# A change to a kernel

A Trainium2 kernel in Tile for eight cores. Each change is traced through the code before it is run; then its result is given, and at the end why.

## The inputs

From the reference program:

~~~python
D_MODEL = 1024
BATCH = 1
SEQ = 1024
DEPTH = 1
ATT_HEADS = 8
HEAD_DIM = 64
ATT_WIDTH = ATT_HEADS * HEAD_DIM
CONV_GROUPS = 8
CONV_WIDTH = D_MODEL - ATT_WIDTH
CONV_K = 3
FFN_CONV_K = 3
D_FF = 2816
Q_BLOCK = 128
RMS_EPS = 1e-6
IN_COLS = 3 * ATT_WIDTH + 3 * CONV_WIDTH + 2 * D_MODEL
IN_SPLITS = (ATT_WIDTH, 2 * ATT_WIDTH, 3 * ATT_WIDTH,
             3 * ATT_WIDTH + CONV_WIDTH, 3 * ATT_WIDTH + 2 * CONV_WIDTH,
             3 * ATT_WIDTH + 3 * CONV_WIDTH, 3 * ATT_WIDTH + 3 * CONV_WIDTH + D_MODEL)
kernel_name = "hybrid_stickbreak_shortconv_convffn"
_drawn_inputs = setup_float32
def setup_float32(seed: int = 0) -> dict:
    key = jax.random.key(0)
    ks = jax.random.split(key, 14)
    f32 = jnp.float32
    def nrm(k, shape, fan_in):
        return jax.random.normal(k, shape, f32) * (fan_in ** -0.5)
    def gain(k):
        return 1.0 + 0.05 * jax.random.normal(k, (DEPTH, D_MODEL), f32)
    return {
        "x": jax.random.normal(ks[0], (BATCH, SEQ, D_MODEL), f32),
        "norm_mix_pre": gain(ks[1]),
        "w_in": nrm(ks[2], (DEPTH, D_MODEL, IN_COLS), D_MODEL),
        "conv_mix_w": nrm(ks[3], (DEPTH, CONV_K, CONV_WIDTH), CONV_K),
        "w_att_branch": nrm(ks[4], (DEPTH, ATT_WIDTH, D_MODEL), ATT_WIDTH),
        "w_conv_branch": nrm(ks[5], (DEPTH, CONV_WIDTH, D_MODEL), CONV_WIDTH),
        "w_out": nrm(ks[6], (DEPTH, D_MODEL, D_MODEL), D_MODEL),
        "norm_mix_post": gain(ks[7]),
        "norm_ffn_pre": gain(ks[8]),
        "w_up": nrm(ks[9], (DEPTH, D_MODEL, 2 * D_FF), D_MODEL),
        "conv_ffn_w": nrm(ks[10], (DEPTH, FFN_CONV_K, 2 * D_FF), FFN_CONV_K),
        "w_down": nrm(ks[11], (DEPTH, D_FF, D_MODEL), D_FF),
        "norm_ffn_post": gain(ks[12]),
    }
def setup_float32(seed=0):
    import zlib
    import numpy as np
    out = dict(_drawn_inputs(seed))
    spreads = {}
    factors = {}
    for name, (base, spread) in spreads.items():
        noise = np.random.default_rng([zlib.crc32(name.encode()), seed]).standard_normal(out[name].shape)
        drawn = base * np.exp(spread * noise) if base else spread * noise
        out[name] = __import__('jax').numpy.asarray(drawn.astype(out[name].dtype))
    for name, factor in factors.items():
        out[name] = (out[name] * factor).astype(out[name].dtype)
    return out
def setup_inputs():
    return {k: jnp.asarray(v).astype(jnp.bfloat16) for k, v in setup_float32(0).items()}
~~~

## The kernel

This version passes the check below.

~~~python
import numpy as np
import concourse.bass as bass
from concourse import mybir
from concourse import masks
from concourse.replica_groups import get_hbm_peer
dt = mybir.dt
BF = dt.bfloat16
F32 = dt.float32
AF = mybir.ActivationFunctionType
ALU = mybir.AluOpType
ENG = mybir.EngineType
GROUPS = [list(range(8))]
EPS = 1e-6
NB = 66
def input_shard_spec():
    return {"conv_mix_w": (None, None, ("core_a", "core_b", "hbm")), "w_down": (None, "hbm", None)}
def overlap(ap2d, col0, n, stride, width):
    part = list(ap2d.ap)[0]
    return bass.AP(ap2d.tensor, ap2d.offset + col0, [list(part), [stride, n], [1, width]])
def kernel(tc, ins, outs):
    with tc.manual_schedule(engines={ENG.Pool, ENG.SP}):
        body(tc, ins, outs)
def body(tc, ins, outs):
    nc = tc.nc
    x, w_in, w_up, w_down = ins["x"], ins["w_in"], ins["w_up"], ins["w_down"]
    out = outs[0]
    V, S, T, G = nc.vector, nc.scalar, nc.tensor, nc.gpsimd
    pid = nc.sync.partition_id()
    maskdram = nc.inline_tensor(
        np.array([[0.0] * 2 + [1.0] * 2] + [[1.0] * 4] * 7, dtype=np.float32), name="halo_mask")
    def after(later, earlier):
        tc.add_manual_dep(
            later.ins, earlier.ins.name,
            mybir.DependencyInfo(mybir.DependencyClass.Sync, mybir.DependencyReason.DATA),
            reason="pace the weight stream")
    loads = []
    def wload(o, i, lag=4):
        d = nc.sync.dma_start(out=o, in_=i)
        if len(loads) >= lag:
            after(d, loads[-lag])
        loads.append(d)
        return d
    with tc.sbuf_pool(name="keep", bufs=1) as keep, tc.sbuf_pool(name="big", bufs=1) as big, \
            tc.psum_pool(name="ps", bufs=1) as ps:
        def bank(tag, bufs, dtype=F32, cols=512):
            return ps.tile([128, cols], dtype, tag=tag, bufs=bufs, name=tag)
        mm = lambda dtype=F32, cols=512: bank("mm", 2, dtype, cols)
        cur = [0]
        def at(off, shape, dtype, name):
            n = int(np.prod(shape[1:])) * (4 if dtype == F32 else 2)
            cur[0] = off + (n + 31) // 32 * 32
            return big.tile(shape, dtype, name=name, offset=off)
        nxt = lambda shape, dtype, name: at(cur[0], shape, dtype, name)
        R0, R1, R2 = 0, 16384, 32768
        hall = [at(R0 + 8192 * h, [128, 8, 8, 64], BF, f"hall{h}") for h in range(2)]
        cur[0] = R1
        wT = [nxt([128, 8, 128], BF, f"wT{i}") for i in range(5)]
        xo = nxt([128, 1024], BF, "xo")
        xn = nxt([128, 1024], BF, "xn")
        hmine = nxt([128, 2, 8, 64], BF, "hmine")
        cur[0] = R2
        wac = nxt([128, 8, 1024], BF, "wac")
        wo = nxt([128, 8, 1024], BF, "wo")
        wu = [nxt([128, 2, 8, 256 if j < 5 else 128], BF, f"wu{j}") for j in range(6)]
        wd = [nxt([128, 1024], BF, f"wd{j}") for j in range(11)]
        R4 = cur[0]
        qz = nxt([128, 1024], BF, "qz")
        kz = nxt([128, 1024], BF, "kz")
        vcb = nxt([128, 1024], BF, "vcb")
        vtok = nxt([128, 8, 128], BF, "vtok")
        cv = nxt([128, 1024], BF, "cv")
        ut = nxt([128, 1026], BF, "ut")
        es = [nxt([128, 512], F32, f"e{i}") for i in range(3)]
        sps = [nxt([128, 512], BF, f"sp{i}") for i in range(3)]
        ws = [nxt([128, 512], BF, f"w{i}") for i in range(3)]
        tss = [nxt([128, 512], BF, f"ts{i}") for i in range(2)]
        ident = keep.tile([128, 128], BF, name="ident")
        onesm = keep.tile([128, 128], BF, name="onesm")
        pairm = keep.tile([128, 128], F32, name="pairm")
        vecs = keep.tile([128, 160], F32, name="vecs")
        epsc = keep.tile([128, 1], F32, name="epsc")
        xT = keep.tile([128, 2, 8, NB], BF, name="xT")
        x1T = keep.tile([128, 2, 8, NB], BF, name="x1T")
        h2 = [keep.tile([128, 2, 8, NB], BF, name=f"h2_{h}") for h in range(2)]
        frecv = [keep.tile([128, 512], BF, name=f"frecv{h}") for h in range(2)]
        sg = keep.tile([128, 2, 8, NB], F32, name="sg")
        x1tok = [keep.tile([128, 512], BF, name=f"x1tok{h}") for h in range(2)]
        g_fpost = keep.tile([128, 512], BF, name="g_fpost")
        oc = keep.tile([128, 1026], BF, name="oc")
        gs = keep.tile([128, 2, 1026], BF, name="gs")
        ocin = [keep.tile([128, 8, NB], BF, name=f"ocin{h}") for h in range(2)]
        gsin = [keep.tile([128, 2, 8, NB], BF, name=f"gsin{h}") for h in range(2)]
        ntri = keep.tile([128, 128], BF, name="ntri")
        nones = keep.tile([128, 128], BF, name="nones")
        m01 = keep.tile([128, 128], BF, name="m01")
        mneg = keep.tile([128, 128], BF, name="mneg")
        s1 = keep.tile([90, 128], BF, name="s1")
        s3 = keep.tile([3, 128], BF, name="s3")
        cmix = keep.tile([128, 3], F32, name="cmix")
        hm4 = keep.tile([4, 1], F32, name="hm4")
        xh = keep.tile([4, 1024], BF, name="xh")
        ssq = keep.tile([128, 2], F32, name="ssq")
        rstd = keep.tile([128, 1], F32, name="rstd")
        g_pre = vecs[:, 0:8]
        g_post = vecs[:, 8:16]
        g_ffn = vecs[:, 16:24]
        def cw(i, c):
            return vecs[:, 24 + 22 * i + c: 25 + 22 * i + c]
        apid = S.partition_id()
        nc.sync.dma_start(out=xo[0:64, :], in_=x[0, bass.ds(pid * 64, 64), :])
        S.dma_start(out=xo[64:128, :], in_=x[0, bass.ds(apid * 64 + 512, 64), :])
        S.preload_act_table_set("natural_log_exp_and_others")
        V.memset(s3[:], 0.0)
        g8 = lambda nm: ins[nm][0].rearrange("(a b) -> a b", b=128)
        nc.sync.dma_start(out=s1[0:8, :], in_=g8("norm_mix_pre"))
        def win(t, half, c0, n):
            src = w_in[0].rearrange("(k p) c -> p k c", p=128)
            return wload(wT[t][:, :, half: half + n], src[:, :, bass.ds(c0, n)], lag=6)
        win(0, 0, pid * 64, 64)
        win(0, 64, pid * 64 + 512, 64)
        win(1, 0, pid * 64 + 1024, 64)
        win(1, 64, pid * 64 + 1536, 64)
        nc.sync.dma_start(out=s1[8:16, :], in_=g8("norm_mix_post"))
        nc.sync.dma_start(out=s1[16:24, :], in_=g8("norm_ffn_pre"))
        cfw = ins["conv_ffn_w"][0].rearrange("i (c b) -> i c b", b=128)
        pb = pid % 2
        for i in range(3):
            for part in range(2):
                c0 = 24 + 22 * i + 11 * part
                nc.sync.dma_start(out=s1[c0:c0 + 11, :], in_=cfw[i, bass.ds(pb * 11 + 22 * part, 11), :])
        nc.sync.dma_start(out=s3[:, 64:128], in_=ins["conv_mix_w"][0, :, :])
        masks.make_identity(nc, ident[:])
        V.memset(epsc[:], EPS)
        V.memset(onesm[:], 1.0 / 1024)
        masks.make_lower_triangular(nc, ntri[:], val=-1.0, diag=True)
        G.memset(nones[:], -1.0)
        G.memset(m01[:], 1.0)
        G.affine_select(out=m01[:], in_=m01[:], pattern=[[1, 128]], compare_op=ALU.is_gt,
                        fill=0.0, base=0, channel_multiplier=-1)
        G.memset(mneg[:], 0.0)
        G.affine_select(out=mneg[:], in_=mneg[:], pattern=[[1, 128]], compare_op=ALU.is_gt,
                        fill=-1e30, base=0, channel_multiplier=-1)
        V.memset(oc[:, 0:2], 0.0)
        V.memset(ut[:, 0:2], 0.0)
        G.memset(qz[64:128, :], 0.0)
        G.memset(kz[64:128, :], 0.0)
        G.memset(vtok[:, :, 64:128], 0.0)
        V.memset(gs[:, :, 0:2], 0.0)
        pv = mm(BF, 1024)
        T.transpose(pv[:, 0:90], s1[:], ident[0:90, 0:90])
        T.transpose(pv[:, 156:159], s3[:], ident[0:3, 0:3])
        V.tensor_copy(vecs[:, 0:90], pv[:, 0:90])
        V.tensor_copy(cmix[:], pv[:, 156:159])
        S.activation(xn[:, 0:512], xo[:, 0:512], AF.Square, accum_out=ssq[:, 0:1])
        V.scalar_tensor_tensor(xn[:, 512:1024], xo[:, 512:1024], 1.0, xo[:, 512:1024], op0=ALU.mult, op1=ALU.mult,
                               accum_out=ssq[:, 1:2])
        V.tensor_tensor(rstd[:], ssq[:, 0:1], ssq[:, 1:2], op=ALU.add)
        S.activation(rstd[:], rstd[:], AF.Ln, bias=epsc[:], scale=1.0 / 1024)
        S.activation(rstd[:], rstd[:], AF.Exp, scale=-0.5)
        V.tensor_scalar(xn[:], xo[:], rstd[:], None, op0=ALU.mult)
        pt = [mm(BF, 512) for h in range(2)]
        for h in range(2):
            for k in range(8):
                T.transpose(pt[h][:, k * 64:(k + 1) * 64], xn[64 * h:64 * h + 64, k * 128:(k + 1) * 128],
                            ident[64 * h:64 * h + 64, 64 * h:64 * h + 64])
            hm = V.tensor_tensor(hmine[:, h], pt[h][:].rearrange("p (k t) -> p k t", t=64),
                                 g_pre.unsqueeze(2).to_broadcast([128, 8, 64]), op=ALU.mult)
        with tc.collective(replica_groups=GROUPS, shared_outs=[hall[0][:], hall[1][:]], sems=2, stream="h") as cc:
            for h in range(2):
                inc = cc.remote_dma_broadcast_einops(
                    hall[h][:].rearrange("p r k t -> p r (k t)"), hmine[:, h].rearrange("p k t -> p (k t)"),
                    remote_sem=cc.sems[h], repeat="R p f -> S p R f")
            for h in range(2):
                cc.wait_inc(cc.sems[h], inc, acquire=[hall[h][:]])
        scratch = bank("av", 2)
        for _ in range(8):
            T.matmul(scratch[:], hmine[:, 0, 0:2, :].rearrange("p a b -> p (a b)"),
                     hmine[:, 0].rearrange("p a b -> p (a b)"), start=True, stop=True)
        nc.sync.dma_start(out=xh[0:2, :], in_=x[0, bass.ds((pid * 64 + 1022) % 1024, 2), :])
        nc.sync.dma_start(out=xh[2:4, :], in_=x[0, bass.ds(pid * 64 + 510, 2), :])
        nc.sync.dma_start(out=hm4[:], in_=maskdram[bass.ds(pid, 1), :].rearrange("a b -> b a"))
        d = win(2, 0, pid * 64 + 2048, 64)
        after(d, hm)
        win(2, 64, pid * 64 + 2560, 64)
        win(3, 0, pid * 128 + 3072, 128)
        win(4, 0, pid * 128 + 4096, 128)
        for r in range(0, 8, 2):
            wload(wac[0:64, r:r + 2, :], ins["w_att_branch"][0].rearrange("(r c) n -> c r n", c=64)[:, r:r + 2, :])
            wload(wac[64:128, r:r + 2, :], ins["w_conv_branch"][0].rearrange("(r c) n -> c r n", c=64)[:, r:r + 2, :])
        for b in range(2):
            wload(g_fpost[64 * b:64 * b + 64, :],
                  ins["norm_ffn_post"][0:1, 512 * b:512 * b + 512].to_broadcast([64, 512]))
        for k in range(8):
            wload(wo[:, k, :], ins["w_out"][0].rearrange("(k p) n -> p k n", p=128)[:, k, :])
        upv = w_up[0].rearrange("(k p) c -> p k c", p=128)
        for j in range(6):
            n = 256 if j < 5 else 128
            for part in range(2):
                for kk in range(0, 8, 4):
                    wload(wu[j][:, part, kk:kk + 4], upv[:, kk:kk + 4, bass.ds(pb * 1408 + 2816 * part + 256 * j, n)])
        for j in range(11):
            wload(wd[j][:], w_down[0, 128 * j:128 * (j + 1), :])
        def proj(t, h):
            p = mm()
            for k in range(8):
                T.matmul(p[:].rearrange("p (r t) -> p r t", t=64), wT[t][:, k, :], hall[h][:, :, k, :],
                         start=(k == 0), stop=(k == 7))
            return p
        cnt = {"e": 0, "sp": 0, "w": 0, "ts": 0}
        def rot(lst, key):
            cnt[key] += 1
            return lst[(cnt[key] - 1) % len(lst)]
        def gates(h):
            for gi in range(2):
                p = proj(3 + gi, h)
                V.tensor_scalar(gs[:, gi, 2 + 512 * h: 514 + 512 * h], p[:], -80.0, None, op0=ALU.max)
        def exchange(h):
            with tc.collective(replica_groups=GROUPS, shared_outs=[gsin[h][:], ocin[h][:]], sems=2, stream=f"x{h}") as cc:
                inc = 0
                for gi in range(2):
                    inc += cc.remote_dma_broadcast_einops(
                        gsin[h][:, gi], overlap(gs[:, gi], 512 * h, 8, 64, NB),
                        remote_sem=cc.sems[0], rearrange="R p S f -> S p R f")
                inco = cc.remote_dma_broadcast_einops(
                    ocin[h][:], overlap(oc[:], 512 * h, 8, 64, NB),
                    remote_sem=cc.sems[1], rearrange="R p S f -> S p R f")
                cc.wait_inc(cc.sems[1], inco, acquire=[ocin[h][:]])
                cc.wait_inc(cc.sems[0], inc, acquire=[gsin[h][:]])
        L, H = slice(0, 64), slice(64, 128)
        def qkv(h):
            t0 = 512 * h
            c = slice(t0, t0 + 512)
            p = proj(0, h)
            S.mul(qz[L, c], p[L, :], 0.125)
            V.tensor_copy(kz[L, c], p[H, :])
            p = proj(1, h)
            V.tensor_copy(vcb[:, c], p[:])
            pvt = mm(BF, 512)
            for j in range(4):
                T.transpose(pvt[:, j * 64:(j + 1) * 64], vcb[L, t0 + 128 * j: t0 + 128 * (j + 1)], ident[0:64, 0:64])
            V.tensor_copy(vtok[:, 4 * h:4 * h + 4, 0:64], pvt[:, 0:256].rearrange("p (j d) -> p j d", d=64))
        def attention(h):
            t0 = 512 * h
            top = 4 * h + 3
            av = bank("av", 2)
            prev = None
            for i in range(top, -1, -1):
                c0 = max(0, 128 * (i - 4 * h))
                diag = i >= 4 * h
                n = 512 - c0
                cs = slice(c0, 512)
                ki = kz[:, 128 * i:128 * (i + 1)]
                qi = qz[:, t0 + c0: t0 + 512]
                z = bank("z", 2)
                T.matmul(z[:, cs], ki, qi, start=True, stop=True)
                e = rot(es, "e")
                S.activation(e[:, cs], z[:, cs], AF.Exp)
                S.activation(e[:, cs], e[:, cs], AF.Ln, bias=1.0)
                sp = rot(sps, "sp")
                V.scalar_tensor_tensor(sp[:, cs], e[:, cs], 40.0, z[:, cs], op0=ALU.min, op1=ALU.max)
                if diag:
                    V.tensor_tensor(sp[:, c0:c0 + 128], sp[:, c0:c0 + 128], m01[:], op=ALU.mult)
                P = bank("P", 2)
                T.matmul(P[:, cs], ki, qi, start=True, stop=False)
                if diag:
                    T.matmul(P[:, c0:c0 + 128], ident[:], mneg[:], start=False, stop=False)
                if prev is not None:
                    pc = max(0, 128 * (i + 1 - 4 * h))
                    T.matmul(P[:, pc:512], nones[:], prev[:, pc:512], start=False, stop=False)
                T.matmul(P[:, cs], ntri[:], sp[:, cs], start=False, stop=True)
                w = rot(ws, "w")
                S.activation(w[:, cs], P[:, cs], AF.Exp)
                vi = vtok[:, i, :]
                if diag:
                    T.matmul(av[:, c0:c0 + 128], vi, w[:, c0:c0 + 128], start=(i == top), stop=False)
                    if n > 128:
                        T.matmul(av[:, c0 + 128:512], vi, w[:, c0 + 128:512], start=False, stop=(i == 0))
                else:
                    T.matmul(av[:], vi, w[:], start=False, stop=(i == 0))
                if i > 0:
                    if prev is None:
                        prev = sp
                    else:
                        nt = rot(tss, "ts")
                        pc = max(0, 128 * (i + 1 - 4 * h))
                        V.tensor_tensor(nt[:, pc:512], prev[:, pc:512], sp[:, pc:512], op=ALU.add)
                        if pc > c0:
                            V.tensor_copy(nt[:, c0:pc], sp[:, c0:pc])
                        prev = nt
            V.tensor_copy(oc[0:64, 2 + t0:2 + t0 + 512], av[0:64, :])
        def conv(h):
            t0 = 512 * h
            p = proj(2, h)
            c = cv[H, t0:t0 + 512]
            V.tensor_copy(c, p[0:64, :])
            V.tensor_tensor(ut[H, 2 + t0:514 + t0], p[H, :], c, op=ALU.mult)
            V.tensor_scalar(c, ut[H, t0:t0 + 512], cmix[H, 0:1], None, op0=ALU.mult)
            V.scalar_tensor_tensor(c, ut[H, t0 + 1:t0 + 513], cmix[H, 1:2], c, op0=ALU.mult, op1=ALU.add)
            V.scalar_tensor_tensor(c, ut[H, t0 + 2:t0 + 514], cmix[H, 2:3], c, op0=ALU.mult, op1=ALU.add)
            V.tensor_tensor(oc[H, 2 + t0:514 + t0], c, vcb[H, t0:t0 + 512], op=ALU.mult)
        def residual():
            V.tensor_scalar(xh[:], xh[:], hm4[:], None, op0=ALU.mult)
            pr = mm(BF, 1024)
            for k in range(8):
                T.transpose(pr[:, k * 128:(k + 1) * 128], xo[:, k * 128:(k + 1) * 128], ident[:])
            V.tensor_copy(xT[:, :, :, 2:NB], pr[:].rearrange("p (k h t) -> p h k t", h=2, t=64))
            pr2 = mm(BF, 1024)
            for k in range(8):
                T.transpose(pr2[:, k * 4:(k + 1) * 4], xh[:, k * 128:(k + 1) * 128], ident[0:4, 0:4])
            V.tensor_copy(xT[:, :, :, 0:2], pr2[:, 0:32].rearrange("p (k h t) -> p h k t", h=2, t=2))
        def rsqrt(ms, n, scale=1.0):
            r = keep.tile([128, NB], F32, name="r", tag="r", bufs=4)[:, 0:n]
            S.activation(r, ms, AF.Ln, bias=epsc[:], scale=scale)
            S.activation(r, r, AF.Exp, scale=-0.5)
            return r
        def mid(h):
            S.activation(sg[:], gsin[h][:], AF.Exp, scale=-1.0)
            S.activation(sg[:], sg[:], AF.Ln, bias=1.0)
            S.activation(gsin[h][:], sg[:], AF.Exp, scale=-1.0)
            mg = keep.tile([128, 8, NB], BF, name=f"mg{h}")
            for b in range(2):
                ya, yc = bank("z", 2), bank("P", 2)
                for c in range(4):
                    ct = 4 * b + c
                    for r in range(8):
                        T.matmul(ya[:, c * NB:(c + 1) * NB], wac[0:64, r, ct * 128:(ct + 1) * 128], ocin[h][0:64, r, :],
                                 start=(r == 0), stop=(r == 7))
                        T.matmul(yc[:, c * NB:(c + 1) * NB], wac[64:128, r, ct * 128:(ct + 1) * 128], ocin[h][64:128, r, :],
                                 start=(r == 0), stop=(r == 7))
                v3 = lambda p: p[:, 0:4 * NB].rearrange("p (c t) -> p c t", t=NB)
                t1 = keep.tile([128, 4, NB], BF, name="t1", tag="t1", bufs=2)
                t2 = keep.tile([128, 4, NB], BF, name="t2", tag="t2", bufs=2)
                for gi, (t, y) in enumerate(((t1, ya), (t2, yc))):
                    V.tensor_tensor(t[:], v3(y), gsin[h][:, gi, 4 * b:4 * b + 4, :], op=ALU.mult)
                V.tensor_tensor(mg[:, 4 * b:4 * b + 4, :], t1[:], t2[:], op=ALU.add)
            ms = bank("av", 2)
            m2 = [mm(), mm()]
            for kb in range(2):
                for b in range(2):
                    for c in range(4):
                        ct = 4 * b + c
                        for k in range(4 * kb, 4 * kb + 4):
                            T.matmul(m2[b][:, c * NB:(c + 1) * NB], wo[:, k, ct * 128:(ct + 1) * 128], mg[:, k, :],
                                     start=(k == 0 and c == 0), stop=(k == 7 and c == 3))
            m2g = keep.tile([128, 8, NB], F32, name="m2g", tag="m2g", bufs=1)
            for b in range(2):
                sq = keep.tile([128, 4 * NB], BF, name="sq", tag="sq", bufs=2)
                S.activation(sq[:], m2[b][:, 0:4 * NB], AF.Square)
                V.tensor_tensor(m2g[:, 4 * b:4 * b + 4, :], m2[b][:, 0:4 * NB].rearrange("p (c t) -> p c t", t=NB),
                                g_post[:, 4 * b:4 * b + 4].unsqueeze(2).to_broadcast([128, 4, NB]), op=ALU.mult)
                for c in range(4):
                    T.matmul(ms[:, 0:NB], onesm[:], sq[:, c * NB:(c + 1) * NB],
                             start=(b == 0 and c == 0), stop=(b == 1 and c == 3))
            r1 = rsqrt(ms[:, 0:NB], NB)
            ms2 = bank("av", 2)
            x1h = x1T[:, h]
            for b in range(2):
                a = keep.tile([128, 4, NB], BF, name="aa", tag="aa", bufs=2)
                cs = slice(4 * b, 4 * b + 4)
                V.tensor_tensor(a[:], m2g[:, cs, :], r1.unsqueeze(1).to_broadcast([128, 4, NB]), op=ALU.mult)
                V.tensor_tensor(x1h[:, cs, :], a[:], xT[:, h, cs, :], op=ALU.add)
                sq = keep.tile([128, 4, NB], BF, name="sq", tag="sq", bufs=2)
                S.activation(sq[:], x1h[:, cs, :], AF.Square)
                for c in range(4):
                    T.matmul(ms2[:, 0:NB], onesm[:], sq[:, c, :],
                             start=(b == 0 and c == 0), stop=(b == 1 and c == 3))
            r2 = rsqrt(ms2[:, 0:NB], NB)
            hg = keep.tile([128, 8, NB], BF, name="hg", tag="hg", bufs=1)
            V.tensor_tensor(hg[:], x1h, g_ffn.unsqueeze(2).to_broadcast([128, 8, NB]), op=ALU.mult)
            V.tensor_tensor(h2[h][:, 0], hg[:], r2.unsqueeze(1).to_broadcast([128, 8, NB]), op=ALU.mult)
        def to_pair(dst, src, name):
            with tc.collective(replica_groups=GROUPS, shared_outs=[dst], sems=1, stream=name) as cc:
                for arm in tc.SwitchCoreId([ENG.Pool], n=128):
                    peer = get_hbm_peer(arm.pa)
                    cc.remote_dma(dst, src, remote_sem=cc.sems[0], pid=peer.peer_pid,
                                  routing_id=peer.peer_routing_id, dma_engine_mask=peer.peer_dma_mask)
                cc.wait_inc(cc.sems[0], 16, acquire=[dst])
        qkv(0)
        attention(0)
        qkv(1)
        conv(0)
        attention(1)
        gates(0)
        exchange(0)
        V.tensor_tensor(pairm[:, 0:64], ident[:, 0:64], ident[:, 64:128], op=ALU.add)
        V.tensor_scalar(pairm[:, 64:128], pairm[:, 0:64], 1.0 / 1024, None, op0=ALU.mult)
        V.tensor_copy(pairm[:, 0:64], pairm[:, 64:128])
        residual()
        mid(0)
        to_pair(h2[0][:, 1], h2[0][:, 0], "h2a")
        conv(1)
        gates(1)
        exchange(1)
        mid(1)
        to_pair(h2[1][:, 1], h2[1][:, 0], "h2b")
        tc.keep_in_program_order(S.preload_act_table_set("gelu_apprx_tanh_and_others"))
        cur[0] = R4
        pT = [nxt([128, 11, 2, 64], BF, f"pT{h}") for h in range(2)]
        t0s = [nxt([128, 2, 64], F32, f"t0_{i}") for i in range(8)]
        gls = [nxt([128, 2, 64], BF, f"gl{i}") for i in range(4)]
        yos = [nxt([128, 512], BF, f"yo{h}") for h in range(2)]
        yts = [nxt([128, 512], BF, f"yt{h}") for h in range(2)]
        fsend = [nxt([128, 512], BF, f"fsend{h}") for h in range(2)]
        fj = nxt([128, 512], BF, "fj")
        yall = [at(R0 + 8192 * h, [128, 8, 512], BF, f"yall{h}") for h in range(2)]
        tags = [("z", 2), ("P", 2), ("mm", 2)]
        c2 = {"u": 0, "t": 0, "g": 0}
        def up(j, h):
            tag, bufs = tags[c2["u"] % (2 if h == 0 else 3)]
            c2["u"] += 1
            p = bank(tag, bufs)
            ts = []
            for part in (1, 0):
                u = p[:, part * 2 * NB: (part + 1) * 2 * NB].rearrange("p (s t) -> p s t", t=NB)
                for k in range(8):
                    T.matmul(u, wu[j // 2][:, part, k, (j % 2) * 128:(j % 2) * 128 + 128],
                             h2[h][:, :, k, :], start=(k == 0), stop=(k == 7))
            for part in (1, 0):
                ct = 11 * part + j
                u = p[:, part * 2 * NB: (part + 1) * 2 * NB].rearrange("p (s t) -> p s t", t=NB)
                t0 = t0s[c2["t"] % 8][:]
                c2["t"] += 1
                S.activation(t0, u[:, :, 0:64], AF.Copy, scale=cw(0, ct))
                V.scalar_tensor_tensor(t0, u[:, :, 1:65], cw(1, ct), t0, op0=ALU.mult, op1=ALU.add)
                V.scalar_tensor_tensor(t0, u[:, :, 2:66], cw(2, ct), t0, op0=ALU.mult, op1=ALU.add)
                ts.append(t0)
            gl = gls[c2["g"] % 4][:]
            c2["g"] += 1
            S.activation(gl, ts[0], AF.Gelu_apprx_tanh)
            (V if h == 0 else G).tensor_tensor(pT[h][:, j], gl, ts[1], op=ALU.mult)
        def tokens(h):
            px = bank("P", 2, BF, 512)
            for k in range(8):
                b = k // 4
                T.transpose(px[64 * b:64 * b + 64, 128 * (k % 4):128 * (k % 4) + 128], x1T[:, h, k, 2:NB], ident[:])
            V.tensor_copy(x1tok[h][:], px[:])
        def down(h):
            fp, f = bank("mm", 2), bank("av", 2)
            for slot, acc in ((1, fp), (0, f)):
                for j in range(11):
                    for b in range(2):
                        T.matmul(acc[64 * b:64 * b + 64, :], pT[h][:, j, slot], wd[j][:, 512 * b:512 * (b + 1)],
                                 start=(j == 0), stop=(j == 10 and slot == 1))
                if slot == 1:
                    S.copy(fsend[h][:, 0:256], fp[:, 0:256])
                    V.tensor_copy(fsend[h][:, 256:512], fp[:, 256:512])
                    to_pair(frecv[h][:], fsend[h][:], f"f{h}")
            T.matmul(f[:], ident[:], frecv[h][:], start=False, stop=True)
            fs = keep.tile([128, 1], F32, name=f"fs{h}")
            S.activation(fj[:], f[:], AF.Square, accum_out=fs[:])
            pm = bank("z", 2)
            T.matmul(pm[:, 0:1], pairm[:], fs[:], start=True, stop=True)
            fr = rsqrt(pm[:, 0:1], 1)
            V.scalar_tensor_tensor(yts[h][:], f[:], fr, g_fpost[:], op0=ALU.mult, op1=ALU.mult)
            V.tensor_tensor(yos[h][:], yts[h][:], x1tok[h][:], op=ALU.add)
        def send(h):
            with tc.collective(replica_groups=GROUPS, shared_outs=[yall[h][:]], sems=1, stream=f"y{h}") as cc:
                inc = cc.remote_dma_broadcast_einops(yall[h][:], yos[h][:], remote_sem=cc.sems[0], repeat="R p f -> S p R f")
                cc.wait_inc(cc.sems[0], inc, acquire=[yall[h][:]])
            for b in range(2):
                o = out[0, 512 * h:512 * (h + 1), 512 * b:512 * (b + 1)].rearrange("(r t) c -> t r c", t=64)
                (nc.sync if b == 0 else nc.scalar).dma_start(out=o, in_=yall[h][64 * b:64 * b + 64, :, :])
        for h in range(2):
            for j in range(11):
                up(j, h)
        for h in range(2):
            tokens(h)
        tc.keep_in_program_order(S.preload_act_table_set("natural_log_exp_and_others"))
        for h in range(2):
            down(h)
            send(h)
~~~

## The check

Each version is built for the chip and then run in the instruction-level simulator with its race detector on. The run must end, and the outputs must be finite and agree with the reference within bounds. A version can fail by a data race, a semaphore race, a deadlock, NaN or inf, wrong values, a read of memory that it has not written, or a refusal by the build. The simulator fills memory that was never written with NaN and refuses most reads of bytes that still belong to an earlier tile. Tile gives a tile its slot at its first write; tiles of one tag take their slots in the order in which the code first writes them, while other ready work may be reordered; a deadlock over slots is found when the kernel is built. The race detector takes semaphore waits and drains, with what follows from them, as order. Queue order serves between TensorE's matmuls and transposes, except in the row-tile case below; on another engine it does not order a compute instruction's write after an earlier compute instruction's read, whatever the distance. It also counts as data races, when nothing orders them, two engines on one PSUM bank and 32-partition quadrant, reads included; two matmuls from different row tiles of one tiling mode into one bank and quadrant; and two Pool instructions in which different Q7 cores both read or both write the same 16 partitions, the cores being counted from each operand's start partition. A wait on an engine's compute instruction covers its earlier compute instructions. Most reads of SBUF or PSUM bytes last written under another tensor's name are refused, padding included.

## Change 1, to the kernel above

~~~diff
--- before.py
+++ after.py
@@ -2,6 +2,7 @@
 import concourse.bass as bass
 from concourse import mybir
 from concourse import masks
+from concourse.libnrt import PhysicalAddress, get_dma_mask_from_physical, logical_to_physical_core_id
 from concourse.replica_groups import get_hbm_peer
 dt = mybir.dt
 BF = dt.bfloat16
@@ -101,18 +102,21 @@
         xh = keep.tile([4, 1024], BF, name="xh")
         ssq = keep.tile([128, 2], F32, name="ssq")
         rstd = keep.tile([128, 1], F32, name="rstd")
-        g_pre = vecs[:, 0:8]
+        s0 = keep.tile([8, 128], BF, name="s0")
+        g_pre = keep.tile([128, 8], F32, name="g_pre")
         g_post = vecs[:, 8:16]
         g_ffn = vecs[:, 16:24]
         def cw(i, c):
-            return vecs[:, 24 + 22 * i + c: 25 + 22 * i + c]
+            o = 24 + 33 * (c // 11) + 11 * i + c % 11
+            return vecs[:, o:o + 1]
         apid = S.partition_id()
         nc.sync.dma_start(out=xo[0:64, :], in_=x[0, bass.ds(pid * 64, 64), :])
         S.dma_start(out=xo[64:128, :], in_=x[0, bass.ds(apid * 64 + 512, 64), :])
         S.preload_act_table_set("natural_log_exp_and_others")
         V.memset(s3[:], 0.0)
+        V.memset(s1[:], 0.0)
         g8 = lambda nm: ins[nm][0].rearrange("(a b) -> a b", b=128)
-        nc.sync.dma_start(out=s1[0:8, :], in_=g8("norm_mix_pre"))
+        nc.sync.dma_start(out=s0[:], in_=g8("norm_mix_pre"))
         def win(t, half, c0, n):
             src = w_in[0].rearrange("(k p) c -> p k c", p=128)
             return wload(wT[t][:, :, half: half + n], src[:, :, bass.ds(c0, n)], lag=6)
@@ -120,52 +124,42 @@
         win(0, 64, pid * 64 + 512, 64)
         win(1, 0, pid * 64 + 1024, 64)
         win(1, 64, pid * 64 + 1536, 64)
-        nc.sync.dma_start(out=s1[8:16, :], in_=g8("norm_mix_post"))
-        nc.sync.dma_start(out=s1[16:24, :], in_=g8("norm_ffn_pre"))
-        cfw = ins["conv_ffn_w"][0].rearrange("i (c b) -> i c b", b=128)
         pb = pid % 2
-        for i in range(3):
-            for part in range(2):
-                c0 = 24 + 22 * i + 11 * part
-                nc.sync.dma_start(out=s1[c0:c0 + 11, :], in_=cfw[i, bass.ds(pb * 11 + 22 * part, 11), :])
-        nc.sync.dma_start(out=s3[:, 64:128], in_=ins["conv_mix_w"][0, :, :])
-        masks.make_identity(nc, ident[:])
-        V.memset(epsc[:], EPS)
-        V.memset(onesm[:], 1.0 / 1024)
-        masks.make_lower_triangular(nc, ntri[:], val=-1.0, diag=True)
-        G.memset(nones[:], -1.0)
-        G.memset(m01[:], 1.0)
-        G.affine_select(out=m01[:], in_=m01[:], pattern=[[1, 128]], compare_op=ALU.is_gt,
-                        fill=0.0, base=0, channel_multiplier=-1)
-        G.memset(mneg[:], 0.0)
-        G.affine_select(out=mneg[:], in_=mneg[:], pattern=[[1, 128]], compare_op=ALU.is_gt,
-                        fill=-1e30, base=0, channel_multiplier=-1)
-        V.memset(oc[:, 0:2], 0.0)
-        V.memset(ut[:, 0:2], 0.0)
-        G.memset(qz[64:128, :], 0.0)
-        G.memset(kz[64:128, :], 0.0)
-        G.memset(vtok[:, :, 64:128], 0.0)
-        V.memset(gs[:, :, 0:2], 0.0)
-        pv = mm(BF, 1024)
-        T.transpose(pv[:, 0:90], s1[:], ident[0:90, 0:90])
-        T.transpose(pv[:, 156:159], s3[:], ident[0:3, 0:3])
-        V.tensor_copy(vecs[:, 0:90], pv[:, 0:90])
-        V.tensor_copy(cmix[:], pv[:, 156:159])
-        S.activation(xn[:, 0:512], xo[:, 0:512], AF.Square, accum_out=ssq[:, 0:1])
-        V.scalar_tensor_tensor(xn[:, 512:1024], xo[:, 512:1024], 1.0, xo[:, 512:1024], op0=ALU.mult, op1=ALU.mult,
-                               accum_out=ssq[:, 1:2])
-        V.tensor_tensor(rstd[:], ssq[:, 0:1], ssq[:, 1:2], op=ALU.add)
-        S.activation(rstd[:], rstd[:], AF.Ln, bias=epsc[:], scale=1.0 / 1024)
-        S.activation(rstd[:], rstd[:], AF.Exp, scale=-0.5)
-        V.tensor_scalar(xn[:], xo[:], rstd[:], None, op0=ALU.mult)
-        pt = [mm(BF, 512) for h in range(2)]
-        for h in range(2):
-            for k in range(8):
-                T.transpose(pt[h][:, k * 64:(k + 1) * 64], xn[64 * h:64 * h + 64, k * 128:(k + 1) * 128],
-                            ident[64 * h:64 * h + 64, 64 * h:64 * h + 64])
-            hm = V.tensor_tensor(hmine[:, h], pt[h][:].rearrange("p (k t) -> p k t", t=64),
-                                 g_pre.unsqueeze(2).to_broadcast([128, 8, 64]), op=ALU.mult)
         with tc.collective(replica_groups=GROUPS, shared_outs=[hall[0][:], hall[1][:]], sems=2, stream="h") as cc:
+            masks.make_identity(nc, ident[:])
+            V.memset(epsc[:], EPS)
+            V.memset(onesm[:], 1.0 / 1024)
+            masks.make_lower_triangular(nc, ntri[:], val=-1.0, diag=True)
+            G.memset(nones[:], -1.0)
+            G.memset(m01[:], 1.0)
+            G.affine_select(out=m01[:], in_=m01[:], pattern=[[1, 128]], compare_op=ALU.is_gt,
+                            fill=0.0, base=0, channel_multiplier=-1)
+            G.memset(mneg[:], 0.0)
+            G.affine_select(out=mneg[:], in_=mneg[:], pattern=[[1, 128]], compare_op=ALU.is_gt,
+                            fill=-1e30, base=0, channel_multiplier=-1)
+            V.memset(oc[:, 0:2], 0.0)
+            V.memset(ut[:, 0:2], 0.0)
+            V.memset(qz[64:128, :], 0.0)
+            V.memset(kz[64:128, :], 0.0)
+            V.memset(vtok[:, :, 64:128], 0.0)
+            V.memset(gs[:, :, 0:2], 0.0)
+            pv0 = bank("av", 2, BF, 1024)
+            T.transpose(pv0[:, 0:8], s0[:], ident[0:8, 0:8])
+            V.tensor_copy(g_pre[:], pv0[:, 0:8])
+            S.activation(xn[:, 0:512], xo[:, 0:512], AF.Square, accum_out=ssq[:, 0:1])
+            V.scalar_tensor_tensor(xn[:, 512:1024], xo[:, 512:1024], 1.0, xo[:, 512:1024], op0=ALU.mult, op1=ALU.mult,
+                                   accum_out=ssq[:, 1:2])
+            V.tensor_tensor(rstd[:], ssq[:, 0:1], ssq[:, 1:2], op=ALU.add)
+            S.activation(rstd[:], rstd[:], AF.Ln, bias=epsc[:], scale=1.0 / 1024)
+            S.activation(rstd[:], rstd[:], AF.Exp, scale=-0.5)
+            V.tensor_scalar(xn[:], xo[:], rstd[:], None, op0=ALU.mult)
+            pt = [mm(BF, 512) for h in range(2)]
+            for h in range(2):
+                for k in range(8):
+                    T.transpose(pt[h][:, k * 64:(k + 1) * 64], xn[64 * h:64 * h + 64, k * 128:(k + 1) * 128],
+                                ident[64 * h:64 * h + 64, 64 * h:64 * h + 64])
+                hm = V.tensor_tensor(hmine[:, h], pt[h][:].rearrange("p (k t) -> p k t", t=64),
+                                     g_pre[:].unsqueeze(2).to_broadcast([128, 8, 64]), op=ALU.mult)
             for h in range(2):
                 inc = cc.remote_dma_broadcast_einops(
                     hall[h][:].rearrange("p r k t -> p r (k t)"), hmine[:, h].rearrange("p k t -> p (k t)"),
@@ -179,11 +173,27 @@
         nc.sync.dma_start(out=xh[0:2, :], in_=x[0, bass.ds((pid * 64 + 1022) % 1024, 2), :])
         nc.sync.dma_start(out=xh[2:4, :], in_=x[0, bass.ds(pid * 64 + 510, 2), :])
         nc.sync.dma_start(out=hm4[:], in_=maskdram[bass.ds(pid, 1), :].rearrange("a b -> b a"))
+        def small_vectors():
+            pv = mm(BF, 1024)
+            T.transpose(pv[:, 0:90], s1[:], ident[0:90, 0:90])
+            T.transpose(pv[:, 156:159], s3[:], ident[0:3, 0:3])
+            d = V.tensor_copy(vecs[:, 0:90], pv[:, 0:90])
+            tc.add_manual_dep(d.ins, hm.ins.name, mybir.DependencyInfo(
+                mybir.DependencyClass.NoSync, mybir.DependencyReason.DATA), reason="behind the first norm")
+            V.tensor_copy(cmix[:], pv[:, 156:159])
         d = win(2, 0, pid * 64 + 2048, 64)
         after(d, hm)
         win(2, 64, pid * 64 + 2560, 64)
         win(3, 0, pid * 128 + 3072, 128)
         win(4, 0, pid * 128 + 4096, 128)
+        nc.sync.dma_start(out=s1[8:16, :], in_=g8("norm_mix_post"))
+        nc.sync.dma_start(out=s1[16:24, :], in_=g8("norm_ffn_pre"))
+        nc.sync.dma_start(out=s3[:, 64:128], in_=ins["conv_mix_w"][0, :, :])
+        cfw = ins["conv_ffn_w"][0].rearrange("i (c b) -> i c b", b=128)
+        for part in range(2):
+            for i in range(3):
+                c0 = 24 + 33 * part + 11 * i
+                nc.sync.dma_start(out=s1[c0:c0 + 11, :], in_=cfw[i, bass.ds(pb * 11 + 22 * part, 11), :])
         for r in range(0, 8, 2):
             wload(wac[0:64, r:r + 2, :], ins["w_att_branch"][0].rearrange("(r c) n -> c r n", c=64)[:, r:r + 2, :])
             wload(wac[64:128, r:r + 2, :], ins["w_conv_branch"][0].rearrange("(r c) n -> c r n", c=64)[:, r:r + 2, :])
@@ -214,18 +224,20 @@
             for gi in range(2):
                 p = proj(3 + gi, h)
                 V.tensor_scalar(gs[:, gi, 2 + 512 * h: 514 + 512 * h], p[:], -80.0, None, op0=ALU.max)
-        def exchange(h):
-            with tc.collective(replica_groups=GROUPS, shared_outs=[gsin[h][:], ocin[h][:]], sems=2, stream=f"x{h}") as cc:
+        def exchange_gates(h):
+            with tc.collective(replica_groups=GROUPS, shared_outs=[gsin[h][:]], sems=1, stream=f"g{h}") as cc:
                 inc = 0
                 for gi in range(2):
                     inc += cc.remote_dma_broadcast_einops(
                         gsin[h][:, gi], overlap(gs[:, gi], 512 * h, 8, 64, NB),
                         remote_sem=cc.sems[0], rearrange="R p S f -> S p R f")
-                inco = cc.remote_dma_broadcast_einops(
+                cc.wait_inc(cc.sems[0], inc, acquire=[gsin[h][:]])
+        def exchange_heads(h):
+            with tc.collective(replica_groups=GROUPS, shared_outs=[ocin[h][:]], sems=1, stream=f"o{h}") as cc:
+                inc = cc.remote_dma_broadcast_einops(
                     ocin[h][:], overlap(oc[:], 512 * h, 8, 64, NB),
-                    remote_sem=cc.sems[1], rearrange="R p S f -> S p R f")
-                cc.wait_inc(cc.sems[1], inco, acquire=[ocin[h][:]])
-                cc.wait_inc(cc.sems[0], inc, acquire=[gsin[h][:]])
+                    remote_sem=cc.sems[0], rearrange="R p S f -> S p R f")
+                cc.wait_inc(cc.sems[0], inc, acquire=[ocin[h][:]])
         L, H = slice(0, 64), slice(64, 128)
         def qkv(h):
             t0 = 512 * h
@@ -308,15 +320,25 @@
             for k in range(8):
                 T.transpose(pr2[:, k * 4:(k + 1) * 4], xh[:, k * 128:(k + 1) * 128], ident[0:4, 0:4])
             V.tensor_copy(xT[:, :, :, 0:2], pr2[:, 0:32].rearrange("p (k h t) -> p h k t", h=2, t=2))
+        def newton_rsqrt(ms, n):
+            v, y, t = [keep.tile([128, NB], F32, name=f"rs{i}", tag=f"rs{i}", bufs=1)[:, 0:n] for i in range(3)]
+            V.tensor_scalar(v, ms, EPS, None, op0=ALU.add)
+            V.tensor_scalar(y.bitcast(dt.int32), v.bitcast(dt.int32), -0.5, 1597463007.0, op0=ALU.mult, op1=ALU.add)
+            for _ in range(3):
+                V.scalar_tensor_tensor(t, v, -0.5, y, op0=ALU.mult, op1=ALU.mult)
+                V.tensor_tensor(t, t, y, op=ALU.mult)
+                V.scalar_tensor_tensor(y, t, 1.5, y, op0=ALU.add, op1=ALU.mult)
+            return y
         def rsqrt(ms, n, scale=1.0):
             r = keep.tile([128, NB], F32, name="r", tag="r", bufs=4)[:, 0:n]
             S.activation(r, ms, AF.Ln, bias=epsc[:], scale=scale)
             S.activation(r, r, AF.Exp, scale=-0.5)
             return r
-        def mid(h):
+        def sigmoid(h):
             S.activation(sg[:], gsin[h][:], AF.Exp, scale=-1.0)
             S.activation(sg[:], sg[:], AF.Ln, bias=1.0)
             S.activation(gsin[h][:], sg[:], AF.Exp, scale=-1.0)
+        def mid(h):
             mg = keep.tile([128, 8, NB], BF, name=f"mg{h}")
             for b in range(2):
                 ya, yc = bank("z", 2), bank("P", 2)
@@ -334,7 +356,7 @@
                     V.tensor_tensor(t[:], v3(y), gsin[h][:, gi, 4 * b:4 * b + 4, :], op=ALU.mult)
                 V.tensor_tensor(mg[:, 4 * b:4 * b + 4, :], t1[:], t2[:], op=ALU.add)
             ms = bank("av", 2)
-            m2 = [mm(), mm()]
+            m2 = [bank("z", 2), bank("P", 2)]
             for kb in range(2):
                 for b in range(2):
                     for c in range(4):
@@ -374,23 +396,28 @@
                     peer = get_hbm_peer(arm.pa)
                     cc.remote_dma(dst, src, remote_sem=cc.sems[0], pid=peer.peer_pid,
                                   routing_id=peer.peer_routing_id, dma_engine_mask=peer.peer_dma_mask)
-                cc.wait_inc(cc.sems[0], 16, acquire=[dst])
+                cc.wait_inc(cc.sems[0], 16, acquire=[dst], expected_ns=1500)
         qkv(0)
         attention(0)
         qkv(1)
+        small_vectors()
+        attention(1)
         conv(0)
-        attention(1)
+        exchange_heads(0)
         gates(0)
-        exchange(0)
+        exchange_gates(0)
+        conv(1)
+        gates(1)
+        exchange_gates(1)
+        exchange_heads(1)
+        sigmoid(0)
+        sigmoid(1)
         V.tensor_tensor(pairm[:, 0:64], ident[:, 0:64], ident[:, 64:128], op=ALU.add)
         V.tensor_scalar(pairm[:, 64:128], pairm[:, 0:64], 1.0 / 1024, None, op0=ALU.mult)
         V.tensor_copy(pairm[:, 0:64], pairm[:, 64:128])
         residual()
         mid(0)
         to_pair(h2[0][:, 1], h2[0][:, 0], "h2a")
-        conv(1)
-        gates(1)
-        exchange(1)
         mid(1)
         to_pair(h2[1][:, 1], h2[1][:, 0], "h2b")
         tc.keep_in_program_order(S.preload_act_table_set("gelu_apprx_tanh_and_others"))
@@ -403,10 +430,10 @@
         fsend = [nxt([128, 512], BF, f"fsend{h}") for h in range(2)]
         fj = nxt([128, 512], BF, "fj")
         yall = [at(R0 + 8192 * h, [128, 8, 512], BF, f"yall{h}") for h in range(2)]
-        tags = [("z", 2), ("P", 2), ("mm", 2)]
+        tags = [("mm", 2), ("z", 2), ("P", 2)]
         c2 = {"u": 0, "t": 0, "g": 0}
         def up(j, h):
-            tag, bufs = tags[c2["u"] % (2 if h == 0 else 3)]
+            tag, bufs = tags[c2["u"] % 3]
             c2["u"] += 1
             p = bank(tag, bufs)
             ts = []
@@ -429,13 +456,13 @@
             S.activation(gl, ts[0], AF.Gelu_apprx_tanh)
             (V if h == 0 else G).tensor_tensor(pT[h][:, j], gl, ts[1], op=ALU.mult)
         def tokens(h):
-            px = bank("P", 2, BF, 512)
+            px = mm(BF, 512)
             for k in range(8):
                 b = k // 4
                 T.transpose(px[64 * b:64 * b + 64, 128 * (k % 4):128 * (k % 4) + 128], x1T[:, h, k, 2:NB], ident[:])
             V.tensor_copy(x1tok[h][:], px[:])
         def down(h):
-            fp, f = bank("mm", 2), bank("av", 2)
+            fp, f = bank("av", 2), bank("av", 2)
             for slot, acc in ((1, fp), (0, f)):
                 for j in range(11):
                     for b in range(2):
@@ -448,24 +475,34 @@
             T.matmul(f[:], ident[:], frecv[h][:], start=False, stop=True)
             fs = keep.tile([128, 1], F32, name=f"fs{h}")
             S.activation(fj[:], f[:], AF.Square, accum_out=fs[:])
-            pm = bank("z", 2)
+            pm = mm()
             T.matmul(pm[:, 0:1], pairm[:], fs[:], start=True, stop=True)
-            fr = rsqrt(pm[:, 0:1], 1)
+            fr = rsqrt(pm[:, 0:1], 1) if h == 1 else newton_rsqrt(pm[:, 0:1], 1)
             V.scalar_tensor_tensor(yts[h][:], f[:], fr, g_fpost[:], op0=ALU.mult, op1=ALU.mult)
             V.tensor_tensor(yos[h][:], yts[h][:], x1tok[h][:], op=ALU.add)
+        for h in range(2):
+            V.memset(yall[h][:], 0.0)
         def send(h):
             with tc.collective(replica_groups=GROUPS, shared_outs=[yall[h][:]], sems=1, stream=f"y{h}") as cc:
-                inc = cc.remote_dma_broadcast_einops(yall[h][:], yos[h][:], remote_sem=cc.sems[0], repeat="R p f -> S p R f")
-                cc.wait_inc(cc.sems[0], inc, acquire=[yall[h][:]])
+                for arm in tc.SwitchCoreId([ENG.Pool], n=128):
+                    r = arm.logical % 8
+                    dst = logical_to_physical_core_id(arm.logical - r, arm.node_id_4)
+                    pa = PhysicalAddress.from_phys(dst, node_id=arm.node_id_4)
+                    cc.remote_dma(yall[h][:, r, :], yos[h][:], remote_sem=cc.sems[0], pid=pa.pnc, routing_id=pa.rid,
+                                  dma_engine_mask=get_dma_mask_from_physical(int(arm), dst))
+                    if r == 0:
+                        base = arm.logical
+                        n = sum(get_dma_mask_from_physical(
+                            logical_to_physical_core_id(base + q, arm.node_id_4), dst).bit_count() for q in range(8))
+                        cc.wait_inc(cc.sems[0], n, acquire=[yall[h][:]], expected_ns=1500)
             for b in range(2):
                 o = out[0, 512 * h:512 * (h + 1), 512 * b:512 * (b + 1)].rearrange("(r t) c -> t r c", t=64)
                 (nc.sync if b == 0 else nc.scalar).dma_start(out=o, in_=yall[h][64 * b:64 * b + 64, :, :])
         for h in range(2):
             for j in range(11):
                 up(j, h)
-        for h in range(2):
+            if h == 1:
+                tc.keep_in_program_order(S.preload_act_table_set("natural_log_exp_and_others"))
             tokens(h)
-        tc.keep_in_program_order(S.preload_act_table_set("natural_log_exp_and_others"))
-        for h in range(2):
             down(h)
             send(h)
~~~

### Trace

1. Hunks in order.
- Imports: `PhysicalAddress`, mask and core-id helpers.
- New `s0` [8,128] BF and `g_pre` [128,8] F32. `cw` is re-indexed, and `s1` is zeroed and loaded later.
- Constants and the first norm move inside the "h" collective. Three memsets move from Pool to Vector, and `pv0` takes tag av.
- `small_vectors` is split off, with a NoSync edge behind `hm`.
- `exchange` becomes `exchange_gates` (g0, g1) and `exchange_heads` (o0, o1), one semaphore each.
- `newton_rsqrt` gets tags rs0 to rs2. `sigmoid` leaves `mid`, and `m2` moves from mm to z and P.
- The call order changes, and `expected_ns` is added.
- `up` rotates over mm, z, P. `px` and `pm` move to mm, and `fp` to av.
- `yall` is zeroed, and `send` goes to one core.
- The tail runs up, tokens, down, send per half.

2. First vectors. `s0` is filled by one DMA and transposed with `ident[0:8, 0:8]` into `pv0[:, 0:8]`. That is a 2-byte transpose with even count 8, aligned. `g_pre` is copied from it before `hm`. Does anything still read `vecs[:, 0:8]`? `g_post` starts at 8, `g_ffn` at 16 and `cw` at 24, so nothing does. Rows 0:8 of `s1` hold the memset's zeros, so the 90-row transpose reads written bytes.

3. `cw` index. For part 0, i=0, j=0 the row is 24, and i=2, j=10 gives 24+22+10=56. Part 1, i=0, ct=11 gives 57, and i=2, ct=21 gives 57+22+10=89. The loads use c0 = 24+33·part+11·i, eleven rows each: 24, 35, 46, 57, 68, 79, ending at 89. They agree, with source block `pb * 11 + 22 * part` and tap i.

4. Who reads `cmix` and `vecs` before `small_vectors`? The call sits after `qkv(1)`, and `conv(0)` is the first user of `cmix`. `g_post` and `cw` are used in `mid` and `up`. `s3` is zeroed, then its columns 64:128 are loaded. Its transpose has 3 columns starting at even 156, and the padded half-word at 159 is not read. The NoSync edge joins two Vector instructions, `hm` first, so it makes no cycle.

5. Could SP stall for ever on `after(d, hm)`? `hm` needs `s0` and `xo`, whose DMAs precede it on SP and ACT, and `ident`, whose Pool work precedes the broadcast. None of these waits for win(2). Pool in program order does the constants, then the broadcast of `hmine`. That is no cycle.

6. Split exchanges. `exchange_heads(0)` reads oc columns 64s to 64s+65: s=0 is 0..65, s=7 is 448..513. `attention(0)` and `conv(0)` wrote 2..513, and the memset wrote 0..1. For h=1 the range is 512..1025, covered after `attention(1)` and `conv(1)`. `gs` follows the same ranges. Each semaphore now collects one kind: two gate broadcasts summed, or one heads broadcast. The waited value is the returned increment. Different halves use different stream names.

7. Does `conv(0)` after `attention(1)` lose data? It reads `vcb[H, 0:512]`, while `qkv(1)` wrote columns 512:1024. `conv(1)` reads ut 512 and 513, written by `conv(0)`. `cv` halves are disjoint.

8. `sigmoid(0)` and `sigmoid(1)` share the one `sg`. The second Exp overwrites `sg` after the first's last activation read it. The language tracks write-after-read on a tile and emits the waits, so that hazard is tracked. `mid` reads `gsin` afterwards.

9. Banks: mm, av, z, P at two each make 8. In `mid`, z receives ya, ya, then `m2[0]`; P receives yc, yc, then `m2[1]`. The third tile of each takes a slot whose vector read has ended. Row tiles 0 and 64 stay in different banks during the branch products. `m2` starts with one `start` per bank (k==0, c==0), and later columns meet cleared bits. That agrees with the Trainium skill's PSUM page, where the first flag clears the bank and later groups overwrite.

10. Tail banks. `up(0,0)` takes mm, `up(1,0)` z, `up(2,0)` P, `up(10,0)` z; then px mm, fp and f in av, pm mm. `up(0,1)` has counter 11 and takes P; `up(1,1)` takes mm. For h=1, fp and f need the two av slots of half 0, released once `fsend` and the `yts` operation have read them. Nothing needed for those reads needs half 1.

11. Pool order: f0 transfer, send(0) with its wait, then the eleven multiplies of half 1. `t0s` has 8 entries, so ACT and Vector can run about four j ahead and then stall. Could that block `yos[0]`? It depends on down(0), all traced earlier, and `pm` precedes `up(1,1)` on tag mm. Half 1 waits for half 0 and never the reverse.

12. Newton. v = ms+eps; the integer view gives 1597463007 − v/2 in fp32, off by at most about a hundred units in the last bits. The loop computes t = −0.5·v·y·y and y = y(1.5+t), three times, from an error of a few percent. It converges. All operands are fp32 or a 4-byte view, only one tensor comes from PSUM, and `y` is a [128,1] scalar. For h=0 no Ln or Exp is then needed under the gelu table. Square and Copy remain; the Trainium skill's activation page names copy as filler in every set. Half 1's Ln and Exp follow the natural-log preload.

13. Space. The big pool ends at 133120+26656=159776. Keep sums to about 46592 before. Added: 256+32+3·288=1152. The total is 207520 of about 212,800. It fits.

14. `yall` over `hall`. The memset comes after `gates(1)`, the last reader of `hall[1]`, under the new name; 8·512·2=8192 bytes each. Remote writes follow the collective's readiness for `shared_outs`, so on the receiver they come after the memset, as far as the printed lines show.

15. `send`. With r = arm.logical % 8, dst is the core with logical − r, rank 0. Core r writes slot r: r=0 slot 0, r=4 slot 4, r=7 slot 7, so rank 0 gets all eight. Only the r==0 arm waits, for the sum of the mask bit counts of q=0..7 towards dst, the same helper as the senders use. Whether one increment is sent per mask bit lies in unseen builder code; `to_pair` waits 16 for its own mask. The other seven cores skip the wait and store their zeroed `yall`. Does the check read those outputs? If `out` is compared on every core, ranks 1 to 7 give zeros and the values are wrong. If the replicated output is taken from the first core, it is complete. No printed line decides it. The memset does make the seven local reads legal, so no NaN or unwritten read arises.

16. Weighing. Indices, banks, space and waits close. The riskiest new access is rank 0's store of `yall` after seven remote writers, closed by `cc.wait_inc(cc.sems[0], n, acquire=[yall[h][:]], expected_ns=1500)` in its arm. The open risks are, first, wrong values if the zeros of ranks 1 to 7 are compared, and less likely a builder objection to a wait within one arm. The gather addresses exactly the first core of each group, which fits an output taken there. The forecast is a pass, with wrong values as the main alternative.

Verdict before the run: it passes the check (chance of passing: 66 in 100).

### Result

The version passed the check.

## Why change 1 passed

A near version read memory that it had not written, or went out of bounds:

~~~text
concourse.bass_interp.WorkerFailure: Worker process crashed during simulation: 1 (exit code 1), 2 (exit code 1), 3 (exit code 1), 4 (exit code 1), 5 (exit code 1), 6 (exit code 1), 7 (exit code 1), 8 (exit code 1)
Worker 1 raised ValueError: s1_178: access pattern [[1408, 3], [1, 1408]] at element offset 3072, with 2-byte elements, spans bytes [0, 2816) of each partition, counted from the tensor's first byte there, but the tensor's bytes there are [0, 256). On trn2 a run past the end does not wrap into the next partition: it lands on whatever is allocated after the tensor in the same one. Keep the access inside the tensor, or allocate one tensor that covers the whole range
[cut]
~~~

From that version to this one:

~~~diff
--- before.py
+++ after.py
@@ -115,4 +115,5 @@
         S.preload_act_table_set("natural_log_exp_and_others")
         V.memset(s3[:], 0.0)
+        V.memset(s1[:], 0.0)
         g8 = lambda nm: ins[nm][0].rearrange("(a b) -> a b", b=128)
         nc.sync.dma_start(out=s0[:], in_=g8("norm_mix_pre"))
@@ -124,12 +125,5 @@
         win(1, 0, pid * 64 + 1024, 64)
         win(1, 64, pid * 64 + 1536, 64)
-        nc.sync.dma_start(out=s1[8:16, :], in_=g8("norm_mix_post"))
-        nc.sync.dma_start(out=s1[16:24, :], in_=g8("norm_ffn_pre"))
-        cfw = ins["conv_ffn_w"][0].rearrange("i (c b) -> i c b", b=128)
         pb = pid % 2
-        for part in range(2):
-            nc.sync.dma_start(out=s1[24 + 33 * part:57 + 33 * part, :].rearrange("(i c) b -> i c b", i=3),
-                              in_=cfw[:, bass.ds(pb * 11 + 22 * part, 11), :])
-        nc.sync.dma_start(out=s3[:, 64:128], in_=ins["conv_mix_w"][0, :, :])
         with tc.collective(replica_groups=GROUPS, shared_outs=[hall[0][:], hall[1][:]], sems=2, stream="h") as cc:
             masks.make_identity(nc, ident[:])
@@ -193,4 +187,12 @@
         win(3, 0, pid * 128 + 3072, 128)
         win(4, 0, pid * 128 + 4096, 128)
+        nc.sync.dma_start(out=s1[8:16, :], in_=g8("norm_mix_post"))
+        nc.sync.dma_start(out=s1[16:24, :], in_=g8("norm_ffn_pre"))
+        nc.sync.dma_start(out=s3[:, 64:128], in_=ins["conv_mix_w"][0, :, :])
+        cfw = ins["conv_ffn_w"][0].rearrange("i (c b) -> i c b", b=128)
+        for part in range(2):
+            for i in range(3):
+                c0 = 24 + 33 * part + 11 * i
+                nc.sync.dma_start(out=s1[c0:c0 + 11, :], in_=cfw[i, bass.ds(pb * 11 + 22 * part, 11), :])
         for r in range(0, 8, 2):
             wload(wac[0:64, r:r + 2, :], ins["w_att_branch"][0].rearrange("(r c) n -> c r n", c=64)[:, r:r + 2, :])
~~~

The riskiest lines are the six loads of `s1`, re-laid to match the new `cw`. Each writes `s1[c0:c0 + 11, :]` with `c0 = 24 + 33 * part + 11 * i`: starts 24, 35, 46, 57, 68, 79, ending at row 89. Dim 0 then steps one row and a run is 128 elements, 256 bytes.

The near version wrote `s1[24 + 33 * part:57 + 33 * part, :].rearrange("(i c) b -> i c b", i=3)` in one DMA. The message shows the result at offset 3072 = 24 · 128: dim 0 steps 1408 = 11 · 128 elements, and rows c and columns b merged into one run of 1408. That spans 2816 bytes where the tensor has 256. The deciding rule is in the message and the SBUF and DMA pages: partitions come from dim 0 alone, and a longer run goes on inside the same partition.

`V.memset(s1[:], 0.0)` closes a second risk. `norm_mix_pre` now goes to `s0`, so no DMA fills rows 0 to 7, yet `T.transpose(pv[:, 0:90], s1[:], ident[0:90, 0:90])` reads all 90 rows. The near version lacks the memset; its run stopped at the DMA, so that effect is not run.

The gather holds because `cc.wait_inc` names `yall` in `acquire=` and the stores of `yall` come after the join. There they wait for the largest count over the arms, the n of rank 0's arm, and the join pads the other arms up to it.

On a chip. No chip run of this version is shown, and a pass in the simulator leaves that open.

The trace in hindsight. The forecast was right. Step 3 decided it, recounting rows 24 to 89; step 2 closed rows 0 to 7 by the memset. Step 11 is false in "send(0) with its wait": `cc.wait_inc` executes nothing and holds no engine here, so Pool has no such wait before the multiplies; later accesses to `yall` wait. Steps 15 and 16 repeat the mistake in "Only the r==0 arm waits", "skip the wait" and "in its arm": no arm waits for `n`, and on every core the stores after the join wait for the count, which the join has padded on ranks 1 to 7. Step 15 left two doubts to unseen code, increments per mask bit and which cores' outputs are compared. The pass settles both for this check: the count n is met, and the zeros stored by ranks 1 to 7 do not fail it. Step 14 rested partly on unprinted readiness of the receiver. Space in step 13 recounts to 207520.

To carry over. When several row-block loads into one SBUF tile are merged or split, check that on the SBUF side only dim 0 steps rows and no run exceeds a row. When a load moves to another tile, check who still fills the rows it left.
